# A change to a kernel

A Trainium2 kernel in raw Bass. Each change is traced through the code before it is run; then its result is given, and at the end why.

## The inputs

From the reference program:

~~~python
D_MODEL = 1024
BATCH = 1
SEQ = 1024
DEPTH = 1
DEC_BATCH = 8
DEC_SEQ = 8
PAST_LEN = 8192
PAGE_SIZE = 128
D_CONV = D_MODEL
CONV_WIDTH = 31
D_MLSTM = D_MODEL
N_HEADS = 4
HEAD_DIM = D_MLSTM // N_HEADS
CHUNK = 128
D_FF = 2816
N_MOD = 9
N_IN = 2 * D_CONV + 4 * D_MLSTM + 2 * D_MODEL + 2 * N_HEADS
EPS = 1e-6
kernel_name = 'hybrid_conv_mlstm_macaron_step'
_drawn_inputs = setup_inputs
def setup_inputs(seed: int = 0) -> dict:
    key = jax.random.key(seed)
    keys = list(jax.random.split(key, 40))
    cnt = [0]
    def nrm(shape, scale):
        kk = keys[cnt[0]]
        cnt[0] += 1
        return scale * jax.random.normal(kk, shape, jnp.float32)
    L = DEPTH
    d_in = D_MODEL ** -0.5
    inp = {}
    inp['x_prompt'] = nrm((BATCH, SEQ, D_MODEL), 1.0)
    inp['x_sample'] = nrm((DEC_BATCH, DEC_SEQ, D_MODEL), 1.0)
    inp['c_prompt'] = nrm((BATCH, D_MODEL), 1.0)
    inp['c_sample'] = nrm((DEC_BATCH, D_MODEL), 1.0)
    inp['state_conv'] = nrm((L, DEC_BATCH, CONV_WIDTH - 1, D_CONV), 0.5)
    inp['state_C'] = nrm((L, DEC_BATCH, N_HEADS, HEAD_DIM, HEAD_DIM), 0.5)
    inp['state_n'] = nrm((L, DEC_BATCH, N_HEADS, HEAD_DIM), 0.5)
    inp['state_m'] = nrm((L, DEC_BATCH, N_HEADS), 0.5) + 1.0
    inp['w_ada'] = nrm((L, D_MODEL, N_MOD * D_MODEL), 0.5 * d_in)
    inp['b_ada'] = nrm((L, N_MOD * D_MODEL), 0.02)
    inp['norm_ffn1'] = 1.0 + nrm((L, D_MODEL), 0.02)
    inp['w1_gate'] = nrm((L, D_MODEL, D_FF), d_in)
    inp['w1_up'] = nrm((L, D_MODEL, D_FF), d_in)
    inp['w1_down'] = nrm((L, D_FF, D_MODEL), D_FF ** -0.5)
    inp['norm_mix'] = 1.0 + nrm((L, D_MODEL), 0.02)
    inp['w_in'] = nrm((L, D_MODEL, N_IN), d_in)
    inp['b_in'] = nrm((L, N_IN), 0.02).at[:, -N_HEADS:].add(jnp.linspace(3.0, 6.0, N_HEADS))
    inp['w_dw'] = nrm((L, CONV_WIDTH, D_CONV), CONV_WIDTH ** -0.5)
    inp['b_dw'] = nrm((L, D_CONV), 0.02)
    inp['ln_conv_g'] = 1.0 + nrm((L, D_CONV), 0.02)
    inp['ln_conv_b'] = nrm((L, D_CONV), 0.02)
    inp['w_conv_out'] = nrm((L, D_CONV, D_MODEL), D_CONV ** -0.5)
    inp['mh_norm'] = 1.0 + nrm((L, N_HEADS, HEAD_DIM), 0.02)
    inp['w_mlstm_out'] = nrm((L, D_MLSTM, D_MODEL), D_MLSTM ** -0.5)
    inp['w_out'] = nrm((L, D_MODEL, D_MODEL), d_in)
    inp['norm_ffn2'] = 1.0 + nrm((L, D_MODEL), 0.02)
    inp['w2_gate'] = nrm((L, D_MODEL, D_FF), d_in)
    inp['w2_up'] = nrm((L, D_MODEL, D_FF), d_in)
    inp['w2_down'] = nrm((L, D_FF, D_MODEL), D_FF ** -0.5)
    inp['final_norm'] = 1.0 + nrm((D_MODEL,), 0.02)
    return inp
def setup_inputs(seed=0):
    import zlib
    import numpy as np
    out = dict(_drawn_inputs(seed))
    spreads = {}
    factors = {'norm_ffn1': 8.0,
     'b_dw': 8.0,
     'ln_conv_g': 200.0,
     'ln_conv_b': 200.0,
     'mh_norm': 200.0,
     'norm_ffn2': 22.686,
     'final_norm': 23.946}
    for name, (base, spread) in spreads.items():
        noise = np.random.default_rng([zlib.crc32(name.encode()), seed]).standard_normal(out[name].shape)
        drawn = base * np.exp(spread * noise) if base else spread * noise
        out[name] = __import__('jax').numpy.asarray(drawn.astype(out[name].dtype))
    for name, factor in factors.items():
        out[name] = (out[name] * factor).astype(out[name].dtype)
    return out
~~~

## The kernel

This version passes the check below. Parts that the changes do not touch are left out, as marked.

~~~python
from contextlib import ExitStack, contextmanager
import numpy as np
import concourse.bass as bass
from concourse import mybir
from concourse.alu_op_type import AluOpType as ALU
ACT = mybir.ActivationFunctionType
F32 = mybir.dt.float32
F32R = mybir.dt.float32r
I32 = mybir.dt.int32
P = 128
D = 1024
KT = D // P
NP = 1024
NB, TB = 8, 8
NT = NP + NB * TB
GW = 364
GROUPS = [(0, GW), (GW, 2 * GW), (2 * GW, NT)]
W = 3 * GW
LP = NP - 2 * GW
# ... lines 20 to 22 left out
NV = 9
CW = 31
PAST = CW - 1
H = 4
HD = D // H
CH = 128
NC = NP // CH
C1 = HD + 1
# ... lines 31 to 36 stand in the diff
LEAD = 4
UNITS_B = 7
CARRIED_AT = (0, 6)
QUADS = 4
MIXER_UNIT = 66
TH_STORES = (10, 6)
DOWN_UNITS = (2, 3)
EARLY_ADA = 4
JOBS_FFN = 2 * FT + 8 * FG
# ... lines 46 to 53 stand in the diff
        self.n, self.turn, self.per = n, None, 0
    def __call__(self, more=0):
        n = self.n + more
        return n if self.turn is None else self.turn * self.per + n
    def add(self, k=1):
# ... lines 59 to 64 left out
        for t, per in tallies:
            t.turn, t.per = turn, per
        yield turn
        for (t, per), n in zip(tallies, start):
            assert t.n - n == per, (t.n - n, per)
    for (t, per), n in zip(tallies, start):
        t.turn, t.n = None, n + per * times
class Jobs:
# ... lines 73 to 80 left out
    def _take(self, tally):
        tally.add()
        s, freed = self.slot(), self.used()
# ... lines 84 to 87 left out
    def take_part(self):
        return self._take(self.part)
    def per(self, jobs, units, parts):
        return (self.job, jobs), (self.unit, units), (self.part, parts)
def trunk(nc, t_in, t_out):
    with ExitStack() as ctx:
# ... lines 94 to 99 left out
        def place(name, shape, dt, offset):
            return nc.alloc_sbuf_tensor_at(name, shape, dt, offset=offset)
        def own(name, shape, dt=F32):
            return place(name, shape, dt, region(int(np.prod(shape[1:])) * 4))
        TILE = W * 4
# ... lines 105 to 107 left out
        u_hi = own("u_hi", [P, KT, W], F32R)
        u_lo = own("u_lo", [P, KT, W], F32R)
        r_x = region(KT * TILE)
        x = place("x", [P, KT, W], F32, r_x)
        qkvo = place("qkvo", [P, 8, W], F32, r_x)
        a_hi = place("a_hi", [P, KT, W], F32R, r_x)
        a_tmp = place("a_tmp", [P, KT, W], F32, r_x)
        r_y = region(KT * TILE)
        y = place("y", [P, KT, W], F32, r_y)
# ... lines 117 to 122 stand in the diff
        r_s = region(4 * TILE)
        ada = place("ada", [P, AB, D], F32, r_s)
        b_cur = place("b_cur", [P, 2, W], F32, r_s)
        th = place("th", [P, 2, W], F32, r_s + 2 * TILE)
        q_pad = place("q_pad", [P, 2, 2, P], F32, r_s)
        k_pad = place("k_pad", [P, 2, P], F32, r_s + 2048)
# ... lines 129 to 133 left out
        r_z = at[0]
# ... lines 135 to 138 left out
        ktok = own("ktok", [P, HD])
        vaug = own("vaug", [P, C1])
        vws = own("vws", [P, C1])
        dw = own("dw", [P, P])
        tin = own("tin", [P, C1])
# ... lines 144 to 151 stand in the diff
        b_first = place("b_first", [P, 2, W], F32, r_z)
        hid_hi = place("hid_hi", [P, 2, W], F32R, r_z)
        hid_lo = place("hid_lo", [P, 2, W], F32R, r_z + 2 * TILE)
        mods = own("mods", [P, NMOD * KT, NV])
        m_a = own("m_a", [P, 3, KT, NV])
        m_g = own("m_g", [P, 3, KT, NV])
# ... lines 158 to 162 left out
        vecs = own("vecs", [P, 8, KT])
# ... lines 164 to 167 left out
        ap_all = own("ap_all", [P, H, NC + NB])
        apv = own("apv", [4, NC + NB])
        small = own("small", [P, 6, 2])
        inv_den, sq_sum, half_ms, inv_rms, tmp_rms, den = (small[:, n, :] for n in range(6))
        ident = own("ident", [P, P])
# ... lines 173 to 179 stand in the diff
        b_if = own("b_if", [P, 1])
        mc = own("mc", [4, NC + 1])
        ms = own("ms", [4, NB])
        m_fin = own("m_fin", [4, 1 + NB])
        ada_next = place("ada_next", [P, AB, D], F32, r_z)
        ada_sum = place("ada_sum", [P, AB * P], F32, r_z + 4 * TILE)
# ... lines 186 to 194 stand in the diff
        slots = ctx.enter_context(nc.psum_tensor("slots", [P, 2, 3, 512], F32))
        bank_x = ctx.enter_context(nc.psum_tensor("bank_x", [P, 512], F32))
        bank_y = ctx.enter_context(nc.psum_tensor("bank_y", [P, 512], F32))
        x_keep = nc.dram_tensor("x_keep", (P, KT, W), F32, kind="Internal").ap()
        b_keep = nc.dram_tensor("b_keep", (H, P, 2, W), F32, kind="Internal").ap()
        ga_keep = nc.dram_tensor("ga_keep", (KT, P, W), F32, kind="Internal").ap()
        gb_keep = nc.dram_tensor("gb_keep", (KT, P, W), F32, kind="Internal").ap()
        def sem(name):
            return ctx.enter_context(nc.semaphore(name))
        x_in, c_in, consts_in, gate_w_in = (sem(n) for n in ("x_in", "c_in", "consts_in", "gate_w_in"))
        w_in = [sem(f"w_in{i}") for i in range(2)]
        ada_in = [sem(f"ada_in{i}") for i in range(2)]
        w_split, unit_done, part_done = sem("w_split"), sem("unit_done"), sem("part_done")
        w_hi_done = sem("w_hi_done")
        slot_free = [sem("slot_free0"), sem("slot_free1")]
        tables = sem("tables")
        consts_ready, biases_ready, wg_cleared = (sem(n) for n in ("consts_ready", "biases_ready", "wg_cleared"))
        cs_ready, cs_cleared, fold_ready = sem("cs_ready"), sem("cs_cleared"), sem("fold_ready")
# ... lines 213 to 219 stand in the diff
        x_full, x_free, y_full, y_free = sem("x_full"), sem("x_free"), sem("y_full"), sem("y_free")
        o_ready = sem("o_ready")
        pads_ready, d_ready, rd_ready, r_ready, hs_ready = (sem(n) for n in ("pads_ready", "d_ready", "rd_ready", "r_ready", "hs_ready"))
        st_in, st_out = [sem(f"st_in{j}") for j in range(QUADS)], [sem(f"st_out{j}") for j in range(QUADS)]
        c_out, m_out, b_out = sem("c_out"), sem("m_out"), sem("b_out")
        m_ready = sem("m_ready")
        th_out = [sem("th_out0"), sem("th_out1")]
        taps_s, glus_set, y_open = sem("taps_s"), sem("glus_set"), sem("y_open")
        taps_done, glus_in, conv_out = sem("taps_done"), sem("glus_in"), [sem("conv_out0"), sem("conv_out1")]
        b_back = [sem(f"b_back{k}") for k in range(6)]
        g_back = [sem("g_back0"), sem("g_back1")]
        b_hi_done, b_ready = sem("b_hi_done"), sem("b_ready")
        y_cent, ysq_done, ysq_added, y_norm, a_hi_done, a_ready = (
            sem(n) for n in ("y_cent", "ysq_done", "ysq_added", "y_norm", "a_hi_done", "a_ready"))
        z_done, z_hi_done, z_ready = sem("z_done"), sem("z_hi_done"), sem("z_ready")
        out_ready, out_done = sem("out_ready"), [sem(f"out_done{i}") for i in range(4)]
# ... lines 236 to 240 left out
        def per_batch(ap8):
            return ap8.unsqueeze(2).to_broadcast([P, NB, TB])
        def sample3(ap64):
            return ap64.rearrange("p (b t) -> p b t", b=NB)
        def quads(ap64):
            return ap64.rearrange("p (j r) -> p j r", j=QUADS)
        def in_quads(ap128):
            return ap128.rearrange("p (j r) -> p j r", j=QUADS)[:, :, 0:2 * TB]
# ... lines 249 to 290 left out
        def _(sp):
            unit, batch = Tally(), Tally()
            def load_unit(which=None):
# ... lines 294 to 297 left out
                src = t_in["w_units"][n] if unit.turn is None else t_in["w_units"][bass.ds(n, 1)].rearrange("o p n -> p (o n)")
                sp.dma_start(w_raw[:, slot, :], src).then_inc(w_in[slot], 16)
                unit.add()
            def load_ada():
                if batch.turn is None and batch.n < EARLY_ADA:
# ... lines 303 to 305 left out
                    for j in range(AB):
                        tile = 2 * n + j if j < 2 else KT + 2 * n + j - 2
                        sp.dma_start(ada_bufs[i][:, j, :], t_in["ada_units"][tile]).then_inc(ada_in[i], 16)
                else:
                    sp.wait_ge(ada_used, batch())
                    for j in range(AB):
                        n = batch() * AB + j
                        src = t_in["ada_units"][n] if batch.turn is None else t_in["ada_units"][bass.ds(n, 1)].rearrange("o p n -> p (o n)")
                        sp.dma_start(ada[:, j, :], src).then_inc(ada_in[0], 16)
                batch.add()
            sp.dma_start(cs[:], t_in["c"]).then_inc(c_in, 16)
            for dst, name in ((b_ada, "b_ada"), (b_in, "b_in"), (vecs, "vecs"), (w_dw, "w_dw")):
                sp.dma_start(dst[:], t_in[name]).then_inc(consts_in, 16)
            sp.dma_start(b_if[0:4, :], t_in["b_i"]).then_inc(consts_in, 16)
            sp.dma_start(b_if[32:36, :], t_in["b_f"]).then_inc(consts_in, 16)
            sp.dma_start(ms[:], t_in["state_m"]).then_inc(consts_in, 16)
            sp.dma_start(x[:, :, NP:NT], t_in["x_sample"]).then_inc(x_in, 16)
            for k in range(KT):
                sp.dma_start(x[:, k, 0:NP], t_in["x_prompt"][:, k, :]).then_inc(x_tile[k], 16)
# ... lines 325 to 331 left out
            load_unit()
            load_unit()
            load_ada()
            load_unit()
# ... lines 336 to 350 stand in the diff
                sp.dma_start(glus[:, t, :, 0:PAST], t_in["state_conv"][t]).then_inc(glus_in, 16)
            jobs = Jobs()
            jobs.job.n = JOBS_BEFORE_MIXER
            xu, yu = Tally(2), Tally(2)
            stores = [Tally() for _ in range(QUADS)]
            def load_state(h, b):
# ... lines 357 to 359 left out
                sp.dma_start(st[:, j], t_in["state"][h, b]).then_inc(st_in[j], 16)
# ... lines 361 to 393 left out
            def head(h):
# ... lines 395 to 405 left out
                for n in range(UNITS_B):
# ... lines 407 to 412 left out
                    s, _, freed = jobs.take_unit()
# ... lines 414 to 441 left out
            for t in range(2):
# ... lines 443 to 445 left out
                s, _, freed = jobs.take_unit()
# ... lines 447 to 460 left out
            def load_gate(n):
                src = (gb_keep if n < KT else ga_keep)[n % KT]
# ... lines 463 to 531 left out
        def _(pe):
# ... lines 533 to 642 left out
            def reduce_features(src, ready, value):
                s = open_slot()
                pe.wait_ge(ready, value)
                for g, (a, b) in enumerate(GROUPS):
                    last = pe.matmul(slots[:, s, g, 0:b - a], mean[:], src[:, a:b], start=True, stop=True)
                last.then_inc(part_done, 1)
                jobs.take_part()
# ... lines 650 to 657 stand in the diff
                pe.wait_ge(root_ready, p + 1)
                for g in range(3):
                    last = pe.matmul(slots[:, s, g, 0:GW], mean[32 * g:32 * g + 1, :], root_d[32 * g:32 * g + 1, :], start=True, stop=True)
                last.then_inc(part_done, 1)
                jobs.take_part()
            def ffn(p, ada_too):
                at = {(1, 5): (modulate,), (2, 1): (fold_up,), (2, 2): (modulate,), (2, 6): (fold_up,), (2, 7): (modulate,),
                      (3, 3): (fold_up,), (3, 4): (modulate,), (3, 7): (fold_up,)} if ada_too else {}
                def between(n):
                    def step(k):
                        for do in at.get((n, k), ()):
                            do()
                    return step
                project_pair(u_hi, u_lo, h_ready, p * KT, between(1))
                project(u_hi, u_lo, between=between(2))
                project(u_hi, u_lo, between=between(3))
                hid.add(2)
                extra = [(batch, 1), (folds, 1)] if ada_too else []
                with repeat(pe, FG - 1, *jobs.per(12, 6, 6), (hid, 2), *extra):
                    for j in range(4):
                        project(u_hi, u_lo)
                        if ada_too and j == 0:
                            modulate()
                        if ada_too and j == 2:
                            fold_up()
                        if j == 1:
                            down()
                            hid.add(2)
                down_at_once()
# ... lines 687 to 700 left out
            for k in range(KT):
                pe.wait_ge(h_ready, KT + k + 1)
# ... lines 703 to 706 left out
                if k == KT - 1:
                    last.then_inc(part_done, 1)
# ... lines 709 to 714 left out
            pe.wait_ge(rows_dve, 5)
            pe.wait_ge(ada_free, folds.n)
            pe.wait_ge(tables, 7)
            for n in range(4):
                bank, full, free, use = ((bank_x, x_full, x_free, xu), (bank_y, y_full, y_free, yu))[n % 2]
                if n >= 2:
                    pe.wait_ge(free, use())
                if n < 2:
                    for j in range(4):
                        c = 4 * n + j
                        last = pe.transpose(bank[:, j * P:(j + 1) * P], rows[:, ROW_Q, c * CH:(c + 1) * CH], ident[:])
                elif n == 2:
                    for j in range(3):
# ... lines 728 to 734 stand in the diff
                a = i * CH
                k_of = (lambda m: qkvo[:, 2 + m, a:a + CH]) if kind == "p" else (lambda m: k_pad[:, m, :])
                v_of = (lambda m: qkvo[:, 4 + m, a:a + CH]) if kind == "p" else (lambda m: v_pad[:, m, :])
                pe.wait_ge(y_free, yu())
# ... lines 739 to 747 left out
                pe.matmul(bank_y[:, P:2 * P], ident[:], (mask if kind == "p" else mask_s)[:], start=False, stop=True).then_inc(y_full, 1)
# ... lines 749 to 847 left out
        def _(act):
# ... lines 849 to 853 left out
            def split_high():
# ... lines 855 to 858 left out
                act.activation(w_hi[:, slot, :], w_raw[:, slot, :], ACT.Copy).then_inc(w_hi_done, 1)
                ahead.add()
            batch = Tally()
            def ada_copy():
                act.wait_ge(ada_used, batch(1))
                act.activation(ada_sum[:], bank_x[:], ACT.Copy).then_inc(ada_copied, 1)
                batch.add()
            def squares(p, before=None):
                for k in range(KT):
                    if before:
                        before(k)
                    if p > 0:
                        act.wait_ge(x_final, (p - 1) * KT + k + 1)
                    else:
# ... lines 873 to 884 stand in the diff
                act.activation(tile3(dst), bank3(s), ACT.Sqrt, bias=eps[:, 0:1]).then_inc(slot_free[s], 1)
            def norm_root():
                s, done, _ = jobs.take_part()
                act.wait_ge(part_done, done)
                act.activation(root_d, slots[0:STATS, s, 0, 0:GW], ACT.Sqrt, bias=eps_d[0:STATS, 0:1], scale=1.0 / D ** 2).then_inc(slot_free[s], 1)
                s, done, _ = jobs.take_part()
                act.wait_ge(part_done, done)
                act.activation(tile3(rstd), bank3(s), ACT.Copy).then_inc(slot_free[s], 1)
            def norm(p, before_square=None, after_squares=None, before_tile=None):
                squares(p, before_square)
                if after_squares:
                    after_squares()
                norm_root()
                sh = mods[:, 3 * p * KT:(3 * p + 1) * KT, :]
                for k in range(KT):
# ... lines 900 to 907 stand in the diff
                    act.wait_ge(unit_done, done)
                    act.activation(tile3(sg), bank3(s), ACT.Silu).then_inc(slot_free[s], 1)
                def high(j, up):
                    act.wait_ge(slot_free[up[0]], up[2])
                    act.activation(hid_hi[:, j, :], prod, ACT.Copy).then_inc(hid_hi_done, 1)
                for j in range(2):
                    gate()
                    split_high()
                    high(j, jobs.take_unit())
                    if ada_too and j == 0:
                        ada_copy()
                        ada_copy()
                    split_high()
                if ada_too:
                    ada_copy()
                extra = [(batch, 1)] if ada_too else []
                with repeat(act, FG - 1, *jobs.per(12, 6, 6), (ahead, 6), *extra):
                    gate()
                    split_high()
                    if ada_too:
                        ada_copy()
                    up = jobs.take_unit()
                    split_high()
                    for _ in range(2):
                        for _ in range(3):
                            jobs.take_part()
                        jobs.take_unit()
                        split_high()
                    high(0, up)
                    gate()
                    split_high()
                    high(1, jobs.take_unit())
                    split_high()
                for half in range(2):
                    for _ in range(3):
                        jobs.take_part()
                    jobs.take_unit()
# ... lines 945 to 958 left out
            s, done, _ = jobs.take_part()
# ... lines 960 to 962 left out
            act.activation(tile3(rows[0:4, ROW_Z, :]), slots[32:36, s, :, 0:GW], ACT.Identity,
                           bias=b_if[32:36, 0:1]).then_inc(slot_free[s], 1)
# ... lines 965 to 970 left out
            def gate_tile(n, bias):
                s, done, _ = jobs.take_unit()
# ... lines 973 to 995 left out
            def section_a(h):
                for q in carried_at(h - 1):
                    piece(h - 1, *q)
                for j in range(8):
# ... lines 1000 to 1006 left out
                    s, done, _ = jobs.take_unit()
                    act.wait_ge(unit_done, done)
                    samples = slots[:, s, 2, LP:LP + NB * TB]
                    if j < 2:
                        for e in range(2):
                            act.activation(in_quads_of(e, q_pad[:, e, j, :]), quads_of(e, samples), ACT.Identity,
                                           bias=bias_of(h, j), scale=HD ** -0.5)
# ... lines 1014 to 1120 left out
        def _(dve):
# ... lines 1122 to 1125 left out
            def split_low():
                slot = lows.n % 2
                dve.wait_ge(w_hi_done, lows(1))
                dve.tensor_tensor(w_lo[:, slot, :], w_raw[:, slot, :], w_hi[:, slot, :].bitcast(F32),
                                  ALU.subtract).then_inc(w_split, 1)
                lows.add()
            def stt(out, in0, scalar, in1, op0, op1):
                return dve.scalar_tensor_tensor(out=out, in0=in0, scalar=scalar, in1=in1, op0=op0, op1=op1)
            def ada_evac():
                dve.wait_ge(ada_folded, batch(1))
                b = bank_y[:, 0:16 * AB].rearrange("p (j n) -> p j n", j=AB)[:, :, 0:NV]
                if batch.turn is None and batch.n < EARLY_ADA:
# ... lines 1138 to 1140 left out
                    bias = b_ada[:, 0:2 * KT].rearrange("p (s k) -> p s k", s=2)[:, :, n:n + 2].unsqueeze(3).to_broadcast([P, 2, 2, NV])
                elif batch.turn is None:
                    n = batch.n * AB
                    dst, bias = mods[:, n:n + AB, :], b_ada[:, n:n + AB].unsqueeze(2).to_broadcast([P, AB, NV])
                else:
                    n = batch() * AB
                    dst, bias = mods[:, bass.ds(n, AB), :], b_ada[:, bass.ds(n, AB)].unsqueeze(2).to_broadcast([P, AB, NV])
                dve.tensor_tensor(dst, b, bias, ALU.add).then_inc(ada_free, 1)
                batch.add()
            def derive_norm(p, gain):
                stt(m_a[:, p], mods[:, (3 * p + 1) * KT:(3 * p + 2) * KT, :], 1.0,
                    vecs[:, gain, :].unsqueeze(2).to_broadcast([P, KT, NV]), ALU.add, ALU.mult)
# ... lines 1153 to 1201 stand in the diff
                x01 = x[:, m, 0:2 * GW].rearrange("p (g n) -> p g n", g=2)
                stt(x01, slots[:, s, 0:2, 0:GW], g[:, 0:1], x01, ALU.mult, ALU.add)
                stt(x[:, m, 2 * GW:NP], slots[:, s, 2, 0:LP], g[:, 0:1], x[:, m, 2 * GW:NP],
                    ALU.mult, ALU.add).then_inc(slot_free[s], 1)
                dve.drain()
                last = dve.tensor_tensor(x[:, m, NP:NT], x[:, m, NP:NT], xs_tmp[:], ALU.add)
                if final is not None:
                    last.then_inc(final, 1)
            def ffn(p, ada_too, more, before_last=None):
                def product():
                    dve.drain()
                    s, _, freed = jobs.take_unit()
                    dve.wait_ge(slot_free[s], freed)
                    s, done, _ = jobs.take_unit()
                    dve.wait_ge(unit_done, done)
                    dve.tensor_tensor(tile3(prod), tile3(sg), bank3(s), ALU.mult).then_inc(slot_free[s], 1)
                    prods.add()
                def low(j):
                    dve.wait_ge(hid_hi_done, prods())
                    dve.tensor_tensor(hid_lo[:, j, :], prod, hid_hi[:, j, :].bitcast(F32), ALU.subtract).then_inc(hid_ready, 1)
                def down(final=None):
                    for m in range(KT):
                        dve.drain()
                        if m % 4 < 3:
                            s, done, _ = jobs.take_part()
                            dve.wait_ge(part_done, done)
                        else:
                            s, done, _ = jobs.take_unit()
# ... lines 1230 to 1249 left out
                with repeat(dve, FG - 1, *jobs.per(12, 6, 6), (prods, 2), (lows, 6), *extra):
# ... lines 1251 to 1257 left out
                    low(1)
                    split_low()
                    if ada_too:
                        ada_evac()
                if before_last:
# ... lines 1263 to 1276 stand in the diff
            dve.drain()
            dve.tensor_tensor(fold[:], fold[:], ident[:, 96:96 + NV], ALU.add).then_inc(fold_ready, 1)
            dve.wait_ge(consts_in, 16 * 7)
            dve.tensor_scalar(b_in[:, :, 0:2], b_in[:, :, 0:2], HD ** -0.5, None, ALU.mult)
            dve.tensor_scalar(b_in[:, :, 6:8], b_in[:, :, 6:8], 0.5, None, ALU.mult)
            dve.tensor_scalar(b_in[:, :, 8:12:2], b_in[:, :, 8:12:2], 0.5, None, ALU.mult)
            dve.tensor_scalar(b_in[:, :, 12:16], b_in[:, :, 12:16], 0.5, None, ALU.mult)
            dve.tensor_scalar(vecs[:, MH, :], vecs[:, MH, :], 0.5, None, ALU.mult).then_inc(biases_ready, 1)
            def early_mods(k):
                if k % 2 == 0:
                    ada_evac()
                    dve.drain()
                    stt(m_a[:, 0, k:k + 2], mods[:, KT + k:KT + k + 2, :], 1.0,
                        vecs[:, NORM1, k:k + 2].unsqueeze(2).to_broadcast([P, 2, NV]), ALU.add, ALU.mult)
            for k in range(KT):
                sum_tile(0, k)
# ... lines 1293 to 1316 stand in the diff
            def conv_gate(t):
                s, _, freed = jobs.take_unit()
                dve.drain()
                dve.wait_ge(slot_free[s], freed)
                dve.tensor_scalar(th[:, t, :], th[:, t, :], 0.5, 0.5, ALU.mult, ALU.add)
                split_low()
            def conv_value(h1, t):
                dve.drain()
                s, done, _ = jobs.take_unit()
                dve.wait_ge(unit_done, done)
# ... lines 1327 to 1332 left out
                stt(glus[:, t, :, PAST:PAST + TB], sample3(slots[:, s, 2, LP:LP + NB * TB]), b,
                    sample3(th[:, t, NP:NT]), ALU.add, ALU.mult).then_inc(glus_set, 1)
                stt(glu[:, t, PAST + 2 * GW:PAST + NP], slots[:, s, 2, 0:LP], b, th[:, t, 2 * GW:NP],
                    ALU.add, ALU.mult).then_inc(slot_free[s], 1)
# ... lines 1337 to 1344 left out
            dve.memset(mc[:], 0.0).then_inc(rows_dve, 1)
# ... lines 1346 to 1353 left out
            conv_gate(0)
            conv_value(0, 0)
            dve.drain()
            dve.tensor_tensor(r(ROW_Q), r(ROW_I), r(ROW_B), ALU.subtract)
# ... lines 1358 to 1390 stand in the diff
            dve.tensor_copy(in_quads_of(0, rows[:, ROW_P, P:2 * P]), quads_of(0, samples))
            dve.tensor_copy(in_quads_of(1, rows[:, ROW_P, 2 * P:3 * P]), quads_of(1, samples)).then_inc(rows_dve, 1)
            conv_gate(1)
            conv_value(0, 1)
            for n in range(4):
                bank, full, free, use = ((bank_x, x_full, x_free, xu), (bank_y, y_full, y_free, yu))[n % 2]
                dve.wait_ge(full, use.add())
                if n < 2:
                    dst = col[:, 4 * n:4 * n + 4, :].rearrange("p c (q h) -> p c q h", q=4)
                    src = bank[:].rearrange("p (c q e) -> p c q e", c=4, q=4)[:, :, :, 0:4]
                elif n == 2:
                    dst = col_s[:].rearrange("p c (q h) -> p c q h", q=4)
                    src = bank[:, 0:3 * P].rearrange("p (c q e) -> p c q e", c=3, q=4)[:, :, :, 0:4]
                else:
                    dst, src = ap_all[:].rearrange("p h c -> p (h c)"), bank[:, 0:H * (NC + NB)]
                dve.tensor_copy(dst, src).then_inc(free, 1)
            dve.memset(y[:, :, NT:W], 0.0).then_inc(y_open, 1)
# ... lines 1408 to 1411 left out
            for t in range(2):
                dve.memset(th[:, t, NT:W], 0.0).then_inc(th_out[t], 16)
            dve.drain()
            def taps(h):
# ... lines 1416 to 1419 left out
                for j in range(CW):
# ... lines 1421 to 1427 left out
                    for t in range(2):
                        out, src, w = y[:, tiles[t], 0:NP], glu[:, t, j:j + NP], w_dw[:, tiles[t], j:j + 1]
# ... lines 1430 to 1568 left out
            def gated(n):
                m = n % KT
                s, done, _ = jobs.take_unit()
# ... lines 1572 to 1583 left out
            s, done, _ = jobs.take_part()
# ... lines 1585 to 1603 left out
            s, _, freed = jobs.take_part()
            dve.drain()
            dve.wait_ge(slot_free[s], freed)
            dve.reciprocal(yss, yss)
            dve.drain()
            def a_low(k):
                dve.wait_ge(a_hi_done, k + 1)
                dve.tensor_tensor(a_lo[:, k, :], y[:, k, :], a_hi[:, k, :].bitcast(F32), ALU.subtract).then_inc(a_ready, 1)
            for k in range(KT):
                dve.tensor_tensor(y[:, k, :], y[:, k, :], yss, ALU.mult).then_inc(y_norm, 1)
# ... lines 1614 to 1619 left out
            for n in range(KT, 2 * KT):
                gated(n)
                dve.wait_ge(z_hi_done, n - KT + 1)
                dve.tensor_tensor(u_lo[:, n - KT, :], z[:, n - KT, :], u_hi[:, n - KT, :].bitcast(F32), ALU.subtract).then_inc(z_ready, 1)
            for m in range(KT):
                dve.drain()
                s, done, _ = jobs.take_unit()
                dve.wait_ge(unit_done, done)
                dve.wait_ge(x_tile[m], 32)
                residual(s, 1, m, x_final)
                if m < KT - 1:
# ... lines 1631 to 1649 stand in the diff
def _down(w):
    return w.reshape(FG, 2, P, 2, 512).transpose(0, 3, 2, 1, 4).reshape(FG, 2, P, D)
def _ffn_units(gate, up, down):
    g, u, d = _tiles(gate), _tiles(up), _down(down)
    out = [g[0], u[0], g[1], u[1]]
# ... lines 1655 to 1667 left out
def kernel(**inputs):
# ... lines 1669 to 1678 left out
    vecs = np.stack([a["norm_ffn1"][0], a["norm_mix"][0], a["norm_ffn2"][0], a["final_norm"], a["b_dw"][0],
# ... lines 1680 to 1703 left out
    t_in = {n: nc.dram_tensor(n + "_dram", v.shape, F32, kind="ExternalInput").ap() for n, v in arrays.items()}
# ... lines 1705 to 1717 left out
~~~

## The check

Each version is built for the chip and then run in the instruction-level simulator with its race detector on. The run must end, and the outputs must be finite and agree with the reference within bounds. A version can fail by a data race, a semaphore race, a deadlock, NaN or inf, wrong values, a read of memory that it has not written, or a refusal by the build. The simulator fills memory that was never written with NaN and refuses most reads of bytes that still belong to an earlier tile.

## Change 1, to the kernel above

~~~diff
--- before.py
+++ after.py
@@ -31,6 +31,7 @@
 NMOD = 9
 EPS = 1e-6
 STATS = 96
+ADDED = KT - 3
 MASKED = -1e30
 ROOT_BITS = float(0x5F3759DF - 0x400000 - 2 ** 31)
 AB = 4
@@ -46,8 +47,6 @@
 JOBS_BEFORE_MIXER = 2 + JOBS_FFN + 2 + 1
 JOBS_BEFORE_TAIL = JOBS_BEFORE_MIXER + 8 * KT
 MEANS_AFTER = (1, 4)
-ADDED = KT - 1
-BY_POOL = ()
 N_UNITS = 2 * (2 * FT + 2 * FG) + 8 * KT + 3 * KT
 class Tally:
     def __init__(self, n=0):
@@ -117,6 +116,7 @@
         a_lo = place("a_lo", [P, KT, W], F32R, r_y)
         work = place("work", [P, KT, W], F32, r_y)
         sg, prod, ss, rstd = (work[:, i] for i in (0, 1, 2, 3))
+        smp = work[:, 1, 0:KT * NB * TB]
         root_d = work[0:STATS, 0, 0:GW]
         sq = [work[:, 4], work[:, 5]]
         tn = [work[:, 6], work[:, 7]]
@@ -144,8 +144,8 @@
         hn_of = {kind: own(f"hn_{kind}", [P, C1]) for kind in "ps"}
         tin_s = own("tin_s", [P, C1])
         hs_of = {"p": own("hs_p", [P, HD]), "s": tin_s[:, 0:HD]}
-        g_row = own("g_row", [4, NT])
-        g_pad = own("g_pad", [4, P])
+        g_row = own("g_row", [P, NT])
+        g_pad = own("g_pad", [P, P])
         if at[0] < r_z + KT * TILE:
             region(r_z + KT * TILE - at[0])
         z = place("z", [P, KT, W], F32, r_z)
@@ -173,7 +173,7 @@
         mask = own("mask", [P, P])
         mask_s = own("mask_s", [P, P])
         mean = own("mean", [P, P])
-        head_row = own("head_row", [4, H, P])
+        head_row = own("head_row", [P, H, P])
         eps = own("eps", [P, 1])
         eps_d = own("eps_d", [P, 1])
         one = own("one", [P, 1])
@@ -186,9 +186,10 @@
         cs_wide = place("cs_wide", [P, KT, 32], F32, r_z + 4 * TILE + AB * P * 4)
         fold = place("fold", [P, NV], F32, r_z + 4 * TILE + AB * P * 4 + KT * 32 * 4)
         ada_bufs = [ada, ada_next]
-        wg_hi = place("wg_hi", [P, KT, 36], F32R, r_z)
-        wg_lo = place("wg_lo", [P, KT, 36], F32R, r_z + KT * 36 * 4)
-        wg_raw = place("wg_raw", [P, KT, 36], F32, r_z + 2 * KT * 36 * 4)
+        r_wg = r_z + 4 * TILE + 4096
+        wg_hi = place("wg_hi", [P, KT, 36], F32R, r_wg)
+        wg_lo = place("wg_lo", [P, KT, 36], F32R, r_wg + KT * 36 * 4)
+        wg_raw = place("wg_raw", [P, KT, 36], F32, r_wg + 2 * KT * 36 * 4)
         rows = place("rows", [P, KT, W], F32, r_y)
         NORM1, NORM2, NORM3, NORMF, B_DW, LN_G, LN_B, MH = range(8)
         ROW_I, ROW_Z, ROW_E, ROW_1, ROW_B, ROW_T, ROW_Q, ROW_P = range(8)
@@ -213,7 +214,7 @@
         ada_used, ada_copied, ada_folded, ada_free = (sem(n) for n in ("ada_used", "ada_copied", "ada_folded", "ada_free"))
         sq_done, sq_added, t_ready, hi_ready, h_ready = (sem(n) for n in ("sq_done", "sq_added", "t_ready", "hi_ready", "h_ready"))
         x_final = sem("x_final")
-        root_ready = sem("root_ready")
+        root_ready, s_ready, s_hi_done = sem("root_ready"), sem("s_ready"), sem("s_hi_done")
         hid_hi_done, hid_ready = sem("hid_hi_done"), sem("hid_ready")
         x_out, x_tile = sem("x_out"), [sem(f"x_tile{k}") for k in range(KT)]
         wg_ready, rows_act, rows_dve = sem("wg_ready"), sem("rows_act"), sem("rows_dve")
@@ -336,15 +337,15 @@
             load_ada()
             load_unit()
             load_ada()
+            sp.wait_ge(wg_cleared, 1)
+            sp.dma_start(wg_raw[:, :, 0:4], t_in["w_if"][:, :, 0:4]).then_inc(gate_w_in, 16)
+            sp.dma_start(wg_raw[:, :, 32:36], t_in["w_if"][:, :, 4:8]).then_inc(gate_w_in, 16)
             with repeat(sp, FG - 1, (unit, 6), (batch, 1)):
                 load_ada()
                 for n in range(6):
                     load_unit()
             load_unit()
             load_unit()
-            sp.wait_ge(wg_cleared, 1)
-            sp.dma_start(wg_raw[:, :, 0:4], t_in["w_if"][:, :, 0:4]).then_inc(gate_w_in, 16)
-            sp.dma_start(wg_raw[:, :, 32:36], t_in["w_if"][:, :, 4:8]).then_inc(gate_w_in, 16)
             sp.wait_ge(x_final, KT)
             sp.dma_start(x_keep, x[:]).then_inc(x_out, 16)
             for t in range(2):
@@ -650,8 +651,12 @@
             def norm_statistics(p):
                 s = open_slot()
                 pe.wait_ge(sq_added, (p + 1) * ADDED)
-                for g in range(3):
-                    last = pe.matmul(slots[32 * g:32 * g + 32, s, 0, 0:GW], mean[:, 0:32], ss[:, g * GW:(g + 1) * GW], start=True, stop=True)
+                for n, src in enumerate((ss, sq[0], sq[1])):
+                    if n:
+                        pe.wait_ge(sq_done, p * KT + KT - 2 + n)
+                    for g in range(3):
+                        last = pe.matmul(slots[32 * g:32 * g + 32, s, 0, 0:GW], mean[:, 0:32], src[:, g * GW:(g + 1) * GW],
+                                         start=(n == 0), stop=(n == 2))
                 last.then_inc(part_done, 1)
                 jobs.take_part()
                 s = open_slot()
@@ -728,7 +733,7 @@
                         last = pe.transpose(bank[:, j * P:(j + 1) * P], rows[:, ROW_P, j * P:(j + 1) * P], ident[:])
                 else:
                     for h in range(H):
-                        last = pe.matmul(bank[:, h * (NC + NB):(h + 1) * (NC + NB)], head_row[:, h, :], apv[:], start=True, stop=True)
+                        last = pe.matmul(bank[:, h * (NC + NB):(h + 1) * (NC + NB)], head_row[0:4, h, :], apv[:], start=True, stop=True)
                 last.then_inc(full, 1)
                 use.add()
             def opening(h, kind, i):
@@ -873,12 +878,9 @@
                         act.wait_ge(x_tile[k], 16)
                         if k == 0:
                             act.wait_ge(x_in, 16)
-                    if k == 0:
-                        act.activation(ss, x[:, k, :], ACT.Square).then_inc(sq_done, 1)
-                    else:
-                        if k > 2:
-                            act.wait_ge(sq_added, ADDED * p + k - 2)
-                        act.activation(sq[k % 2][:, 0:NT], x[:, k, 0:NT], ACT.Square).then_inc(sq_done, 1)
+                    if k > 2:
+                        act.wait_ge(sq_added, ADDED * p + k - 2)
+                    act.activation(sq[k % 2] if k else ss, x[:, k, :], ACT.Square).then_inc(sq_done, 1)
             def root(dst):
                 s, done, _ = jobs.take_part()
                 act.wait_ge(part_done, done)
@@ -900,8 +902,13 @@
                     if before_tile:
                         before_tile(k)
                     act.wait_ge(t_ready, p * KT + k + 1)
-                    act.activation(u_hi[:, k, 0:NP], tn[k % 2][:, 0:NP], ACT.Identity, bias=sh[:, k, 0:1])
-                    act.activation(u_hi[:, k, NP:NT], tn[k % 2][:, NP:NT], ACT.Copy).then_inc(hi_ready, 1)
+                    last = act.activation(u_hi[:, k, 0:NP], tn[k % 2][:, 0:NP], ACT.Identity, bias=sh[:, k, 0:1])
+                    if p == 0:
+                        last = act.activation(u_hi[:, k, NP:NT], tn[k % 2][:, NP:NT], ACT.Copy)
+                    last.then_inc(hi_ready, 1)
+                    if p and k == 0:
+                        act.wait_ge(s_ready, p)
+                        act.activation(u_hi[:, :, NP:NT], smp.rearrange("p (k n) -> p k n", k=KT), ACT.Copy).then_inc(s_hi_done, 1)
             def ffn(ada_too=False):
                 def gate():
                     s, done, _ = jobs.take_unit()
@@ -1153,49 +1160,78 @@
             def derive_gate(p):
                 dve.tensor_scalar(m_g[:, p], mods[:, (3 * p + 2) * KT:(3 * p + 3) * KT, :], 0.5, None, ALU.mult)
             def sum_tile(p, k):
-                if k and k not in BY_POOL:
+                if 1 <= k <= ADDED:
                     dve.drain()
                     dve.wait_ge(sq_done, KT * p + k + 1)
-                    dve.wait_ge(sq_added, ADDED * p + k - 1)
                     dve.tensor_tensor(ss[:, 0:NT], ss[:, 0:NT], sq[k % 2][:, 0:NT], ALU.add).then_inc(sq_added, 1)
-            def reciprocal_of_root(after_sums=None):
-                if after_sums:
-                    after_sums()
+            def reciprocal_of_root():
                 s, _, freed = jobs.take_part()
                 dve.drain()
                 dve.wait_ge(slot_free[s], freed)
                 dve.reciprocal(root_d, root_d).then_inc(root_ready, 1)
-                s, _, freed = jobs.take_part()
+                s, done, freed = jobs.take_part()
+                dve.wait_ge(part_done, done)
+                return s, freed
+            def first_norm(before_tile, after_first):
+                s, freed = reciprocal_of_root()
                 dve.wait_ge(slot_free[s], freed)
-            def norm(p, after_sums=None, before_tile=None, after_first=None):
-                reciprocal_of_root(after_sums)
-                sh = mods[:, 3 * p * KT:(3 * p + 1) * KT, :]
+                sh = mods[:, 0:KT, :]
                 def scaled(k):
                     t = tn[k % 2]
                     ts = sample3(t[:, NP:NT])
-                    if before_tile:
-                        before_tile(k)
+                    before_tile(k)
                     dve.drain()
                     dve.tensor_tensor(t[:, NP:NT], x[:, k, NP:NT], rstd[:, NP:NT], ALU.mult)
-                    stt(t[:, 0:NP], x[:, k, 0:NP], m_a[:, p, k, 0:1], rstd[:, 0:NP], ALU.mult, ALU.mult)
-                    dve.drain()
-                    dve.tensor_tensor(ts, ts, per_batch(m_a[:, p, k, 1:NV]), ALU.mult)
+                    stt(t[:, 0:NP], x[:, k, 0:NP], m_a[:, 0, k, 0:1], rstd[:, 0:NP], ALU.mult, ALU.mult)
+                    dve.drain()
+                    dve.tensor_tensor(ts, ts, per_batch(m_a[:, 0, k, 1:NV]), ALU.mult)
                     dve.drain()
                     dve.tensor_tensor(ts, ts, per_batch(sh[:, k, 1:NV]), ALU.add).then_inc(t_ready, 1)
                 def low(k):
                     t = tn[k % 2]
-                    dve.wait_ge(hi_ready, p * KT + k + 1)
+                    dve.wait_ge(hi_ready, k + 1)
                     stt(u_lo[:, k, 0:NP], t[:, 0:NP], sh[:, k, 0:1], u_hi[:, k, 0:NP].bitcast(F32), ALU.add, ALU.subtract)
                     dve.tensor_tensor(u_lo[:, k, NP:NT], t[:, NP:NT], u_hi[:, k, NP:NT].bitcast(F32),
                                       ALU.subtract).then_inc(h_ready, 1)
                 scaled(0)
                 for k in range(1, KT):
                     scaled(k)
-                    if k == 1 and after_first:
+                    if k == 1:
                         after_first()
                     low(k - 1)
                 dve.drain()
                 low(KT - 1)
+            def norm(p):
+                sh = mods[:, 3 * p * KT:(3 * p + 1) * KT, :]
+                all_k = smp.rearrange("p (k n) -> p k n", k=KT)
+                all_b = smp.rearrange("p (k b t) -> p k b t", k=KT, b=NB)
+                x_b = x[:, :, NP:NT].rearrange("p k (b t) -> p k b t", b=NB)
+                per = lambda ap: ap.unsqueeze(3).to_broadcast([P, KT, NB, TB])
+                dve.drain()
+                dve.tensor_tensor(all_b, x_b, per(m_a[:, p, :, 1:NV]), ALU.mult)
+                s, freed = reciprocal_of_root()
+                t = tn[0]
+                pair = lambda ap: ap[:, 0:2 * GW].rearrange("p (g n) -> p g n", g=2)
+                stt(pair(t), pair(x[:, 0, :]), m_a[:, p, 0, 0:1], slots[:, s, 0:2, 0:GW], ALU.mult, ALU.mult)
+                stt(t[:, 2 * GW:NP], x[:, 0, 2 * GW:NP], m_a[:, p, 0, 0:1], slots[:, s, 2, 0:LP], ALU.mult, ALU.mult).then_inc(t_ready, 1)
+                dve.wait_ge(slot_free[s], freed)
+                dve.tensor_tensor(all_k, all_k, rstd[:, NP:NT].unsqueeze(1).to_broadcast([P, KT, NB * TB]), ALU.mult)
+                dve.drain()
+                dve.tensor_tensor(all_b, all_b, per(sh[:, :, 1:NV]), ALU.add).then_inc(s_ready, 1)
+                def scaled(k):
+                    dve.drain()
+                    stt(tn[k % 2][:, 0:NP], x[:, k, 0:NP], m_a[:, p, k, 0:1], rstd[:, 0:NP], ALU.mult, ALU.mult).then_inc(t_ready, 1)
+                def low(k):
+                    dve.wait_ge(hi_ready, p * KT + k + 1)
+                    return stt(u_lo[:, k, 0:NP], tn[k % 2][:, 0:NP], sh[:, k, 0:1], u_hi[:, k, 0:NP].bitcast(F32), ALU.add, ALU.subtract)
+                low(0)
+                dve.wait_ge(s_hi_done, p)
+                dve.tensor_tensor(u_lo[:, :, NP:NT], all_k, u_hi[:, :, NP:NT].bitcast(F32), ALU.subtract).then_inc(h_ready, 1)
+                scaled(1)
+                for k in range(2, KT):
+                    scaled(k)
+                    low(k - 1).then_inc(h_ready, 1)
+                low(KT - 1).then_inc(h_ready, 1)
             def residual(s, p, m, final=None):
                 g = m_g[:, p, m, :]
                 dve.tensor_tensor(sample3(xs_tmp[:]), sample3(slots[:, s, 2, LP:LP + NB * TB]), per_batch(g[:, 1:NV]), ALU.mult)
@@ -1263,14 +1299,17 @@
                     before_last()
                 down(x_final)
             dve.memset(cs_wide[:], 0.0).then_inc(cs_cleared, 1)
+            dve.memset(wg_raw[:], 0.0).then_inc(wg_cleared, 1)
             dve.memset(x[:, :, NT:W], 0.0)
             dve.memset(small[:], 0.0)
+            dve.memset(g_row[:], 0.0)
+            dve.memset(g_pad[:], 0.0)
             dve.memset(slots[:], 0.0)
             dve.memset(mean[:], 1.0 / D)
             dve.memset(eps_d[:], EPS / D ** 2)
             dve.memset(eps[:], EPS).then_inc(consts_ready, 1)
             dve.wait_ge(tables, 4)
-            dve.tensor_copy(head_row[:], ident[0:4, 0:H].unsqueeze(2).to_broadcast([4, H, P]))
+            dve.tensor_copy(head_row[:], ident[:, 0:H].unsqueeze(2).to_broadcast([P, H, P]))
             dve.tensor_tensor(fold[:], ident[:, 0:NV], ident[:, 32:32 + NV], ALU.add)
             dve.drain()
             dve.tensor_tensor(fold[:], fold[:], ident[:, 64:64 + NV], ALU.add)
@@ -1293,24 +1332,22 @@
             def first_units():
                 split_low()
                 split_low()
-            norm(0, before_tile=early_mods, after_first=first_units)
+            first_norm(early_mods, first_units)
             def derive_others():
                 dve.drain()
                 derive_norm(1, NORM2)
                 derive_norm(2, NORM3)
                 derive_gate(1)
                 derive_gate(2)
-            ffn(0, True, True, derive_others)
-            dve.drain()
-            dve.memset(wg_raw[:], 0.0).then_inc(wg_cleared, 1)
-            sum_tile(1, KT - 1)
-            split_low()
+                split_gate_weights()
             def split_gate_weights():
                 dve.wait_ge(gate_w_in, 32)
                 dve.tensor_copy(wg_hi[:], wg_raw[:])
                 dve.drain()
                 dve.tensor_tensor(wg_lo[:], wg_raw[:], wg_hi[:].bitcast(F32), ALU.subtract).then_inc(wg_ready, 1)
-            norm(1, split_gate_weights)
+            ffn(0, True, True, derive_others)
+            split_low()
+            norm(1)
             def r(i, a=0, b=NT, p=0):
                 return rows[p:p + 4, i, a:b]
             convs = [Tally(), Tally()]
@@ -1358,33 +1395,32 @@
             dve.drain()
             for i, (a, L) in enumerate(segs):
                 m0 = mc[:, i:i + 1] if i < NC else ms[:, i - NC:i - NC + 1]
-                dve.tensor_tensor_scan(g_row[:, a:a + L], r(ROW_Q, a, a + L), r(ROW_Q, a, a + L), m0, ALU.max, ALU.max)
+                dve.tensor_tensor_scan(g_row[0:4, a:a + L], r(ROW_Q, a, a + L), r(ROW_Q, a, a + L), m0, ALU.max, ALU.max)
                 if i < NC:
                     dve.drain()
-                    dve.tensor_tensor(mc[:, i + 1:i + 2], g_row[:, a + L - 1:a + L], r(ROW_B, a + L - 1, a + L), ALU.add)
+                    dve.tensor_tensor(mc[:, i + 1:i + 2], g_row[0:4, a + L - 1:a + L], r(ROW_B, a + L - 1, a + L), ALU.add)
                     dve.drain()
             dve.drain()
             dve.tensor_copy(m_fin[:, 0:1], mc[:, NC:NC + 1])
-            dve.tensor_tensor(m_fin[:, 1:1 + NB], g_row[:, NP + TB - 1:NT:TB], r(ROW_B, NP + TB - 1, NT)[:, ::TB], ALU.add).then_inc(m_ready, 1)
-            gp = g_row[:, 0:NP].rearrange("p (c l) -> p c l", c=NC)
-            gs = g_row[:, NP:NT].rearrange("p (c l) -> p c l", c=NB)
+            dve.tensor_tensor(m_fin[:, 1:1 + NB], g_row[0:4, NP + TB - 1:NT:TB], r(ROW_B, NP + TB - 1, NT)[:, ::TB], ALU.add).then_inc(m_ready, 1)
+            gp = g_row[0:4, 0:NP].rearrange("p (c l) -> p c l", c=NC)
+            gs = g_row[0:4, NP:NT].rearrange("p (c l) -> p c l", c=NB)
             def rp(i):
                 return r(i, 0, NP).rearrange("p (c l) -> p c l", c=NC)
             def rs(i):
                 return r(i, NP, NT).rearrange("p (c l) -> p c l", c=NB)
             dve.tensor_tensor(rp(ROW_I), mc[:, 0:NC].unsqueeze(2).to_broadcast([4, NC, CH]), gp, ALU.subtract)
             dve.tensor_tensor(rs(ROW_I), ms[:].unsqueeze(2).to_broadcast([4, NB, TB]), gs, ALU.subtract)
-            dve.tensor_tensor(r(ROW_Z), r(ROW_B), g_row[:], ALU.add).then_inc(rows_dve, 1)
+            dve.tensor_tensor(r(ROW_Z), r(ROW_B), g_row[0:4, :], ALU.add).then_inc(rows_dve, 1)
             dve.tensor_tensor(rp(ROW_T), rp(ROW_Q), gp[:, :, CH - 1:CH].to_broadcast([4, NC, CH]), ALU.subtract)
             dve.tensor_tensor(rs(ROW_T), rs(ROW_Q), gs[:, :, TB - 1:TB].to_broadcast([4, NB, TB]), ALU.subtract).then_inc(rows_dve, 1)
             dve.wait_ge(rows_act, 2)
             dve.tensor_copy(apv[:, 0:NC], rows[32:36, ROW_Q, CH - 1:NP:CH])
             dve.tensor_copy(apv[:, NC:NC + NB], rows[32:36, ROW_Q, NP + TB - 1:NT:TB]).then_inc(rows_dve, 1)
             dve.drain()
-            dve.tensor_scalar(g_row[:], g_row[:], -1.0, None, ALU.mult)
-            dve.memset(g_pad[:], 0.0)
+            dve.tensor_scalar(g_row[0:4, :], g_row[0:4, :], -1.0, None, ALU.mult)
             dve.drain()
-            dve.tensor_copy(in_quads(g_pad[:]), quads(g_row[:, NP:NT]))
+            dve.tensor_copy(in_quads(g_pad[0:4, :]), quads(g_row[0:4, NP:NT]))
             dve.wait_ge(rows_act, 4)
             samples = rows[:, ROW_Q, NP:NT]
             dve.tensor_copy(in_quads(rows[:, ROW_P, 0:P]), quads(samples))
@@ -1631,19 +1667,23 @@
                     split_low()
                 if m:
                     sum_tile(2, m - 1)
-            sum_tile(2, KT - 1)
             split_low()
             norm(2)
             ffn(2, False, False)
             assert lows.n == N_UNITS, (lows.n, N_UNITS)
-            sum_tile(3, KT - 1)
-            reciprocal_of_root()
+            s, freed = reciprocal_of_root()
             for k in range(KT):
                 dve.drain()
                 if k >= 4:
                     dve.wait_ge(out_done[k % 4], 16 * (k // 4))
-                stt(work[:, 4 + k % 4, 0:NT], x[:, k, 0:NT], vecs[:, NORMF, k:k + 1], rstd[:, 0:NT],
-                    ALU.mult, ALU.mult).then_inc(out_ready, 1)
+                out, g = work[:, 4 + k % 4, :], vecs[:, NORMF, k:k + 1]
+                if k == 0:
+                    pair = lambda ap: ap[:, 0:2 * GW].rearrange("p (g n) -> p g n", g=2)
+                    stt(pair(out), pair(x[:, 0, :]), g, slots[:, s, 0:2, 0:GW], ALU.mult, ALU.mult)
+                    stt(out[:, 2 * GW:NT], x[:, 0, 2 * GW:NT], g, slots[:, s, 2, 0:NT - 2 * GW], ALU.mult, ALU.mult).then_inc(out_ready, 1)
+                    dve.wait_ge(slot_free[s], freed)
+                else:
+                    stt(out[:, 0:NT], x[:, k, 0:NT], g, rstd[:, 0:NT], ALU.mult, ALU.mult).then_inc(out_ready, 1)
 def _tiles(w):
     n = w.shape[1] // P
     return w.reshape(KT, P, n, P).transpose(2, 1, 0, 3).reshape(n, P, D)
~~~

### Trace

1. Hunks in order.
- `ADDED` becomes KT - 3 = 5 and `BY_POOL` goes.
- `smp` names 512 floats of `work[:, 1]`, the tile of `prod`.
- `g_row`, `g_pad` and `head_row` grow from 4 to 128 partitions.
- `wg_hi`, `wg_lo` and `wg_raw` move to `r_z + 4 * TILE + 4096`.
- Semaphores `s_ready` and `s_hi_done` are added.
- SP loads the gate weights before the FFN loop.
- PE statistics accumulate `ss`, `sq[0]` and `sq[1]`.
- `apv` is multiplied by `head_row[0:4]`.
- ACT squares all W columns and converts the sample columns once when p > 0.
- DVE: a new `sum_tile`, a split norm, PSUM read in tile 0, early memsets, an earlier gate split, `[0:4]` row slices, and a final norm whose k = 0 reads PSUM.

2. Are all eight squares counted exactly once? `sum_tile` adds k = 1..5 into `ss`, which holds k = 0. The last even square, k = 6, stays in `sq[0]`, and k = 7 stays in `sq[1]`. PE waits for `sq_added` at 5(p+1), then `sq_done` at 8p+7 and 8p+8, which are the seventh and eighth increments. All eight are present.

3. Can ACT overwrite a square that is still to be added? At k = 3 it waits for `sq_added` 5p+1, so k = 1 has left `sq[1]`. At k = 6 it waits for 5p+4 (k = 4 gone), and at k = 7 for 5p+5. At k = 1 and 2 of the next norm the former PE reads are behind the `part_done` that ACT took in `norm_root`. The removed DVE wait on its own `sq_added` is covered by `dve.drain()` in `sum_tile`.

4. PE now streams `src[:, g * GW:(g + 1) * GW]` up to W = 1092. Who writes columns 1088 to 1091 of `sq`? `act.activation(sq[k % 2] if k else ss, x[:, k, :], ...)` does. For p = 0 the source is cleared by `dve.memset(x[:, :, NT:W], 0.0)`, and residuals write only up to NT. For p = 2 the reload of x is left out. The store is `sp.dma_start(x_keep, x[:])`, all W columns. Those four statistics columns feed no output column.

5. Do the accumulation groups damage each other? The order is n outer, g inner, outputs at partitions 0, 32 and 64 of one bank, with start only at n = 0. The Trainium skill's PSUM page says that on this chip a first matmul clears bits in the written quadrants only, so g = 1 does not clear g = 0. The trips n = 1 and 2 add. Each writes 364 floats, inside one bank. Sound.

6. `smp` aliases `prod`. The last `prod` readers are ACT's `high` and DVE's `low`, and `low` waits for `hid_hi_done`. The first `smp` write comes after that and after a drain. For p = 2 the bytes belonged to `y`/`a_lo`. Their use precedes `z_ready` and the output projection, whose results `residual` already consumed. The bytes are free.

7. Counts in norm(1): `t_ready` gets 1 + 7 = 8. `s_ready` reaches 1, and 2 in norm(2), matching `act.wait_ge(s_ready, p)`. `h_ready` gets 1 with the sample low part, then `low(1)` to `low(6)`, then `low(7)`, again 8. ACT reaches its `s_ready` wait after increment `hi_ready` 8p+1. DVE sends `s_ready` before it waits for that. There is no cycle.

8. Buffers: `scaled(2)` rewrites `tn[0]` after `low(0)` waited for `hi_ready` 8p+1, and a drain. `scaled(3)` rewrites `tn[1]` after `low(1)`. `low(7)` waits for 8p+8, which ACT sends only after the matching `t_ready`. The sample product reads `rstd` only behind `dve.wait_ge(slot_free[s], freed)`. All shapes are partition plus at most three free dimensions, and each `stt` has at most one PSUM tensor.

9. The slot read by DVE: `reciprocal_of_root` returns after `part_done`, and ACT's `act.activation(tile3(rstd), bank3(s), ACT.Copy)` starts on the same increment. Can PE refill the slot under DVE, since only ACT frees it? PE's next use needs fresh u; in the gate projection `pe.wait_ge(h_ready, KT + k + 1)` shows it. The first `h_ready` follows both `stt` reads on the in-order DVE. A refill is therefore ordered, provided the left-out projection waits as its arguments `h_ready, p * KT` indicate. In the final norm nothing follows.

10. The two reads themselves remain: ACT and DVE may read the same bank × quadrant together. The PSUM page counts reads against reads as a collision on silicon. No printed line orders the pair, in norm(1), norm(2) or the final norm. As bytes it is read against read, with no write between, so values cannot differ in a memory model. Whether the race detector counts two readers as a bank conflict is not shown. This is the main exposure.

11. The gate weights: TILE = 4368, so `r_wg` is 21568 past `r_z`. `ada_next` ends at 16384, `hid_lo` at 17472, and `fold` at 17472 + 3072 + 36 = 20580. The weights take 3 × 1152, ending at 25024. Nothing printed that is used in FFN 0 overlaps them. The clear precedes the load through `wg_cleared`, the split waits for 32, and SP's wait depends only on the second DVE instruction.

12. Do mixer temporaries touch the moved weights before PE has read them, or does the early `g_row` clear hit a live tile? From `ktok` to `hs_p` is 8896 bytes, so `g_row` starts at X + 8896, where X is what lines 135 to 138 allocate. That is left out. A start beyond 25024 needs X ≥ 16128, and total use up to 34944 allows X up to 21184. The printed padding condition is consistent with such an X, but does not prove it.

13. If so, `g_pad` keeps its startup zeros until the mixer, since no earlier printed use reaches there and z is written only in the tail. The rows 4 to 127 of `head_row` come from `ident[:, 0:H]` and are zero, so the wider contraction adds zeros. `apv` stays at four partitions and matches `head_row[0:4]`. Byte sizes per partition do not grow.

14. Final norm: k = 0 covers 0:728 and 728:1088 (360 columns), then waits for `slot_free`, and k ≥ 1 uses `rstd`. `work[:, 4]` and `work[:, 5]` were last read by the statistics matmuls, already complete.

15. Weighing: no certain failure follows from the printed lines. First in rank is the unordered pair of PSUM readers (B), then an overlap hidden in the allocation of the z region (B or F). The riskiest new access is DVE's read of `slots[:, s, 0:2, 0:GW]`. Its refill hazard is closed by the `h_ready` increments behind it. The forecast is a pass, with B as the alternative.

Verdict before the run: it passes the check (chance of passing: 66 in 100).

### Result

The version failed with a data race.

~~~text
PsumBankConflict: PSUM bank conflict (core 0): Activation READ(slots) and the earlier DVE READ(slots) both use PSUM bank 3, partitions 0-31, and nothing orders them: the earlier instruction is DVE instruction #574 and engine Activation is only synchronized with DVE instructions through #573.
Prior Instruction I-12821 : DVE TensorScalarPtr wait:S[part_done]>=70 out=[dt.float32@work_60_set+6552:[[8736, 128], [1, 728]]] in=[dt.float32@x_54_set:[[8736, 128], [1, 728]], dt.float32@m_a_90_set+72:[[216, 128], [1, 1]], dt.float32@slots_set+1536:[[3072, 128], [512, 2], [1, 364]]] op0=AluOpType.mult reverse0=False op1=AluOpType.mult reverse1=False apply_transpose=False is_tensor_scalar_addr=False is_scalar_tensor_tensor=True is_tensor_tensor_scan=False negate_second_output=False 
Current Instruction I-11331 : ACT Activation wait:S[part_done]>=70 out=[dt.float32@work_60_set+3276:[[8736, 128], [1, 1092]]] in=[dt.float32@slots_set+1536:[[3072, 128], [512, 3], [1, 364]], 0, 1, 0] func=ActivationFunctionType.Copy  update:S[slot_free1]++1
~~~

## Trying a fix

Step 10 found this. DVE #574 is the first `stt` of `norm`, reading `slots[:, s, 0:2, 0:GW]`; Activation's I-11331 is the `rstd` copy. Both wait only for `part_done` 70, meeting in bank 3. Activation's copy must follow DVE's reads, likewise in the final norm.

~~~diff
--- before.py
+++ after.py
@@ -886,5 +886,5 @@
                 act.wait_ge(part_done, done)
                 act.activation(tile3(dst), bank3(s), ACT.Sqrt, bias=eps[:, 0:1]).then_inc(slot_free[s], 1)
-            def norm_root():
+            def norm_root(p=3):
                 s, done, _ = jobs.take_part()
                 act.wait_ge(part_done, done)
@@ -892,4 +892,8 @@
                 s, done, _ = jobs.take_part()
                 act.wait_ge(part_done, done)
+                if 0 < p < 3:
+                    act.wait_ge(t_ready, p * KT + 1)
+                elif p == 3:
+                    act.wait_ge(out_ready, 1)
                 act.activation(tile3(rstd), bank3(s), ACT.Copy).then_inc(slot_free[s], 1)
             def norm(p, before_square=None, after_squares=None, before_tile=None):
@@ -897,5 +901,5 @@
                 if after_squares:
                     after_squares()
-                norm_root()
+                norm_root(p)
                 sh = mods[:, 3 * p * KT:(3 * p + 1) * KT, :]
                 for k in range(KT):
~~~

Each wait counts an increment on the second DVE read, so both reads precede the copy, and `slot_free` then covers them for the refill too. DVE sends that increment without needing the copy, so no cycle forms. The default serves the final norm, whose Activation call is left out and likely has no argument. A hidden overlap of the moved gate weights or of `g_row` remains the larger risk, but a pass is expected. Chance of passing: 80 in 100.

The patched version failed with a data race.

~~~text
RaceCondition: Single-core race (core 0)
WRITE(rows_123) without proper synchronization with prior op READ(work_60) which is DVE instruction #592, but this WRITE is only synchronized with DVE instructions through #591.
Prior Instruction I-12859 : DVE TensorScalarPtr wait:S[hi_ready]>=15 out=[dt.float32r@u_lo_53_set+6552:[[8736, 128], [1, 1024]]] in=[dt.float32@work_60_set+6552:[[8736, 128], [1, 1024]], dt.float32@mods_89_set+270:[[648, 128], [1, 1]], dt.float32@u_hi_52_set+6552:[[8736, 128], [1, 1024]]] op0=AluOpType.add reverse0=False op1=AluOpType.subtract reverse1=False apply_transpose=False is_tensor_scalar_addr=False is_scalar_tensor_tensor=True is_tensor_tensor_scan=False negate_second_output=False  update:S[h_ready]++1
Current Instruction I-12862 : DVE Memset out=[dt.float32@rows_123_set+6552:[[8736, 128], [1, 1092]]] mode=Const constant=0 
~~~

### A second try, on top of the first

The run shows that the bank conflict is gone and that another fault, which it hid, now shows. The prior read #592 waits for `hi_ready` 15, so it is `low(6)` of `norm(1)`, reading `tn[0]`, which is `work[:, 6]`. The current write, I-12862, is a left-out Memset of row 6 of `rows`; `rows` and `work` share `r_y`. After `scaled(7)` come only `low(6)` and `low(7)`, with no drain, so DVE is synchronized only through #591. The old norm, like `first_norm`, drained before `low(KT - 1)`; the change dropped that drain. A repair must finish the last reads before row storage is reused. A drain after `low(KT - 1)` covers `low(6)` and also the read of `tn[1]` by `low(7)`, whichever row is cleared first.

~~~diff
--- before.py
+++ after.py
@@ -1237,4 +1237,5 @@
                     low(k - 1).then_inc(h_ready, 1)
                 low(KT - 1).then_inc(h_ready, 1)
+                dve.drain()
             def residual(s, p, m, final=None):
                 g = m_g[:, p, m, :]
~~~

The drain ends every DVE read of `work` before `rows` is written, and it changes no count and no space. PE and ACT reads of that storage are already behind `part_done`, `hi_ready` and `s_hi_done`. In `norm(2)` the drain is harmless. What remains is a later fault not yet reached: an overlap of `g_row` or `g_pad` in the z region, or the default wait in the final norm. A pass is more likely than not. Chance of passing: 80 in 100.

The patched version passed the check.

The pass confirms both cures in the simulator. Activation's copy now follows the DVE reads of tile 0. The default `p=3` guesses at a left-out call. DVE instruction #591 is the `stt` of `scaled(7)`: its `t_ready` increment lets Activation send the `hi_ready` increment for which `low(7)` waits, and that chain orders it.

## Why change 1 failed

The rule that decides the first failure is in its message and on the Trainium skill's PSUM page: two engines may not access one bank × quadrant together, reads included. Before the change DVE waited for `slot_free[s]`, ACT's own increment, and then read only `rstd`.

The second rule is the one that the race detector applied: DVE's program order alone does not order a write behind an earlier read of the same bytes. A drain or a chain of semaphores has to. Whether a chip would meet this second fault is not shown. The old drain before `low(KT - 1)` gave that to the last read of `tn[0]`.

A chip is exposed to the first fault too: the page measured `PSUM_COLLISION` and wrong data for ScalarE and VectorE reads that overlap. No chip run is shown.

The trace in hindsight. Step 10 found the pair and left the outcome open with "Whether the race detector counts two readers as a bank conflict is not shown". The PSUM page lists reads against reads as a collision, which was reason enough to expect a failure.

Step 10's "values cannot differ in a memory model" left aside what the same page measured: colliding readers mostly get wrong data. Step 15's "no certain failure follows" was therefore false, and so was its forecast of a pass. Step 9's refill argument holds, but the `h_ready` increments order only PE's refill, not ACT's copy.

The second fault was missed. Step 8 followed `tn` only inside the norm, and no step asked what happens when `rows` takes over the bytes of `work`, or noticed that the drain before `low(KT - 1)` was gone.

The suspicion of an overlap in the z region, in steps 12 and 15, rests on addresses that the patched version keeps, and that version passed the check.

To carry over. When a change lets one engine read a PSUM slot directly while another engine still copies it out, look for a semaphore, or a chain of them, between the two readers. Two waits on the same producer increment order neither, and on trn2 read against read in one bank × quadrant is a conflict. When a routine is rewritten, also check which drain or wait near its end protected the next user of its storage.
